# A change to a kernel

A Trainium2 kernel in raw Bass. Each change is traced through the code before it is run; then its result is given, and at the end why.

## The inputs

From the reference program:

~~~python
D_MODEL = 1024
BATCH = 1
SEQ = 1024
DEPTH = 1
MEM_LEN = 256
SB_HEADS = 8
SB_HEAD_DIM = D_MODEL // 16
SB_WIDTH = SB_HEADS * SB_HEAD_DIM
SB_BLOCK = 128
RET_HEADS = 4
RET_QK_DIM = D_MODEL // 8
RET_V_DIM = 2 * RET_QK_DIM
RET_QK_WIDTH = RET_HEADS * RET_QK_DIM
RET_V_WIDTH = RET_HEADS * RET_V_DIM
RET_CHUNK = 128
ROPE_BASE = 10000.0
N_BRANCHES = 2
OFF_SB_Q = 0
OFF_SB_K = OFF_SB_Q + SB_WIDTH
OFF_SB_V = OFF_SB_K + SB_WIDTH
OFF_RET_Q = OFF_SB_V + SB_WIDTH
OFF_RET_K = OFF_RET_Q + RET_QK_WIDTH
OFF_RET_V = OFF_RET_K + RET_QK_WIDTH
OFF_RET_G = OFF_RET_V + RET_V_WIDTH
OFF_GATE = OFF_RET_G + RET_V_WIDTH
IN_WIDTH = OFF_GATE + N_BRANCHES * D_MODEL
MEM_HEADS = 4
MEM_HEAD_DIM = D_MODEL // MEM_HEADS
FFN_HIDDEN = -(-8 * D_MODEL // (3 * 256)) * 256
DN_ALPHA = (2.0 * DEPTH) ** 0.25
DN_BETA = (8.0 * DEPTH) ** -0.25
LN_EPS = 1e-5
kernel_name = "hybrid_stickbreak_retention_deepnorm"
_drawn_inputs = setup_inputs
def setup_inputs(seed: int = 0) -> dict:
    key = jax.random.key(seed)
    ks = jax.random.split(key, 24)
    nrm = lambda k, shape: jax.random.normal(k, shape, jnp.float32)
    def dense(k, fan_in, fan_out, scale=1.0):
        return nrm(k, (DEPTH, fan_in, fan_out)) * (fan_in ** -0.5) * scale
    gain = lambda k: 1.0 + 0.02 * nrm(k, (DEPTH, D_MODEL))
    bias = lambda k, n: 0.02 * nrm(k, (DEPTH, n))
    col_scale = jnp.concatenate([
        jnp.ones((OFF_SB_V,), jnp.float32),
        jnp.full((SB_WIDTH,), DN_BETA, jnp.float32),
        jnp.ones((2 * RET_QK_WIDTH,), jnp.float32),
        jnp.full((RET_V_WIDTH,), DN_BETA, jnp.float32),
        jnp.ones((RET_V_WIDTH + N_BRANCHES * D_MODEL,), jnp.float32)])
    mem_kv_scale = jnp.concatenate([jnp.ones((D_MODEL,), jnp.float32),
                                    jnp.full((D_MODEL,), DN_BETA, jnp.float32)])
    return {
        "x": nrm(ks[0], (BATCH, SEQ, D_MODEL)),
        "mem": nrm(ks[1], (BATCH, MEM_LEN, D_MODEL)),
        "w_in": dense(ks[2], D_MODEL, IN_WIDTH) * col_scale,
        "b_gate": bias(ks[3], N_BRANCHES * D_MODEL),
        "w_sb_o": dense(ks[4], SB_WIDTH, D_MODEL),
        "w_ret_o": dense(ks[5], RET_V_WIDTH, D_MODEL),
        "w_mix_o": dense(ks[6], D_MODEL, D_MODEL, DN_BETA),
        "ln1_g": gain(ks[7]),
        "ln1_b": bias(ks[8], D_MODEL),
        "w_mem_q": dense(ks[9], D_MODEL, D_MODEL),
        "w_mem_kv": dense(ks[10], D_MODEL, 2 * D_MODEL) * mem_kv_scale,
        "w_mem_o": dense(ks[11], D_MODEL, D_MODEL, DN_BETA),
        "ln2_g": gain(ks[12]),
        "ln2_b": bias(ks[13], D_MODEL),
        "w_ffn_in": dense(ks[14], D_MODEL, 2 * FFN_HIDDEN, DN_BETA),
        "w_ffn_out": dense(ks[15], FFN_HIDDEN, D_MODEL, DN_BETA),
        "ln3_g": gain(ks[16]),
        "ln3_b": bias(ks[17], D_MODEL),
    }
def setup_inputs(seed=0):
    import zlib
    import numpy as np
    out = dict(_drawn_inputs(seed))
    spreads = {}
    factors = {'b_gate': 38.346,
     'ln1_g': 7.769,
     'ln1_b': 8.092,
     'ln2_g': 7.929,
     'ln2_b': 7.542,
     'ln3_g': 8.162,
     'ln3_b': 8.212}
    for name, (base, spread) in spreads.items():
        noise = np.random.default_rng([zlib.crc32(name.encode()), seed]).standard_normal(out[name].shape)
        drawn = base * np.exp(spread * noise) if base else spread * noise
        out[name] = __import__('jax').numpy.asarray(drawn.astype(out[name].dtype))
    for name, factor in factors.items():
        out[name] = (out[name] * factor).astype(out[name].dtype)
    return out
~~~

## The kernel

This version passes the check below. Parts that the changes do not touch are left out, as marked.

~~~python
from contextlib import ExitStack
import numpy as np
import concourse.bass as bass
from concourse import mybir
ALU = mybir.AluOpType
ACT = mybir.ActivationFunctionType
F32 = mybir.dt.float32
F32R = mybir.dt.float32r
AX_X = mybir.AxisListType.X
P = 128
D = 1024
SEQ = 1024
HALF = 512
KT = D // P
MEM = 256
# ... lines 16 to 18 left out
RET_HEADS, RET_QK, RET_V = 4, 128, 256
RET_WIDTH = RET_HEADS * RET_V
MEM_HEADS, MEM_DIM = 4, 256
# ... lines 22 to 24 left out
ALPHA = 2.0 ** 0.25
EPS = 1e-5
# ... lines 27 to 30 left out
BLK_GATE_SB, BLK_GATE_RET = 36, 44
CH_RET, CH_GRET, CH_SB, CH_GSB, CH_MIX, CH_MEM, CH_MO, CH_FFN = 0, 24, 40, 56, 64, 72, 96, 104
U_RET, U_GRET, U_SB, U_GSB, U_MIX, U_MEM, U_MO, U_FFN = 0, 40, 56, 136, 148, 156, 180, 188
# ... lines 34 to 39 stand in the diff
        def sem(name):
            return ctx.enter_context(nc.semaphore(name))
        def sb(stack, name, shape, dt=F32):
            return stack.enter_context(nc.sbuf_tensor(name, shape, dt))
        x_hi = sb(ctx, "x_hi", [P, KT, SEQ], F32R)
        x_lo = sb(ctx, "x_lo", [P, KT, SEQ], F32R)
        acc = sb(ctx, "acc", [P, KT, SEQ])
# ... lines 47 to 49 left out
        par = sb(ctx, "par", [P, 64])
# ... lines 51 to 53 left out
        ln_ones = sb(ctx, "ln_ones", [P, P], F32R)
# ... lines 55 to 70 left out
        with ExitStack() as st:
# ... lines 72 to 84 left out
            with ExitStack() as s2:
                sbo_hi, sbo_lo = sb(s2, "sbo_hi", [P, 4, SEQ], F32R), sb(s2, "sbo_lo", [P, 4, SEQ], F32R)
                gate_sb = sb(s2, "gate_sb", [P, 2, SEQ])
# ... lines 88 to 96 stand in the diff
            y_out = sb(st, "y_out", [P, KT, SEQ])
        with ExitStack() as st:
            mem_raw = sb(st, "mem_raw", [P, KT, MEM])
            mem_hi, mem_lo = sb(st, "mem_hi", [P, KT, MEM], F32R), sb(st, "mem_lo", [P, KT, MEM], F32R)
            mk_hi, mk_lo = sb(st, "mk_hi", [P, 2, MEM], F32R), sb(st, "mk_lo", [P, 2, MEM], F32R)
            mv_T = sb(st, "mv_T", [P, 2, MEM])
# ... lines 103 to 110 stand in the diff
                pT_hi = [sb(s2, f"pT_hi{hf}", [P, 2, HALF], F32R) for hf in range(2)]
                pT_lo = [sb(s2, f"pT_lo{hf}", [P, 2, HALF], F32R) for hf in range(2)]
                neg_max, row_sum, inv_sum = ([sb(s2, f"{n}{hf}", [P, 4]) for hf in range(2)]
                                             for n in ("neg_max", "row_sum", "inv_sum"))
        unit = ctx.enter_context(nc.psum_tensor("unit", [P, 2, SEQ], F32))
        aux = ctx.enter_context(nc.psum_tensor("aux", [P, 4, HALF], F32))
        w_loaded = [sem(f"w_loaded{s}") for s in range(2)]
        w_hi_done, w_split, chunk_started = sem("w_hi_done"), sem("w_split"), sem("chunk_started")
# ... lines 119 to 122 left out
        unit_ready = sem("unit_ready")
        unit_drained = [sem(f"unit_drained{s}") for s in range(2)]
# ... lines 125 to 137 left out
        sqkv_hi, stick_scanned, w_ready, wt_ready, wt_hi, wt_split, sbo_ready, sbo_stored = (
            sem(n) for n in ("sqkv_hi", "stick_scanned", "w_ready", "wt_ready", "wt_hi", "wt_split",
                             "sbo_ready", "sbo_stored"))
        sbo_hi_done, sbo_split, branch_summed = sem("sbo_hi_done"), sem("sbo_split"), sem("branch_summed")
        mem_loaded, mem_hi_done, mem_split = sem("mem_loaded"), sem("mem_hi_done"), sem("mem_split")
        mkq_hi, s_ready, max_ready, neg_ready, exp_done, inv_ready, prob_ready = (
# ... lines 144 to 157 stand in the diff
        def _(sp):
            sp.dma_start(ident[:], consts[0]).then_inc(consts_loaded, 16)
            sp.dma_start(causal[:], consts[1]).then_inc(consts_loaded, 16)
            sp.dma_start(par[:], params).then_inc(consts_loaded, 16)
# ... lines 162 to 168 left out
            for s in range(2):
                sp.dma_start(w_raw[:, s, :], stream8[s]).then_inc(w_loaded[s], 16)
            stream(stream8, 2, 2, 140, 8 * P)
# ... lines 172 to 181 stand in the diff
                with pool.Fori(0, count // 2) as i:
                    for s in range(2):
                        c = i * 2 + (chunk + s)
                        pool.wait_ge(w_loaded[s], i * 16 + (chunk // 2 + 1) * 16)
                        pool.wait_ge(chunk_started, c)
                        pool.tensor_tensor(w_hi[s][:, 0:width], w_raw[:, s, 0:width], one[:].to_broadcast([P, width]),
                                           ALU.mult).then_inc(w_hi_done, 1)
                        pool.wait_ge(w_hi_done, c + 1)
                        pool.tensor_tensor(w_lo[s][:, 0:width], w_raw[:, s, 0:width], f32(w_hi[s][:, 0:width]),
                                           ALU.subtract).then_inc(w_split, 1)
            pool.memset(one[:], 1.0).then_inc(one_ready, 1)
            pool.wait_ge(one_ready, 1)
            for s in range(2):
# ... lines 195 to 198 left out
                pool.tensor_tensor(w_lo[s][:], w_raw[:, s, :], f32(w_hi[s][:]), ALU.subtract).then_inc(w_split, 1)
            def single(c):
                s = c % 2
                pool.wait_ge(w_loaded[s], (c // 2 + 1) * 16)
                pool.wait_ge(chunk_started, c)
                pool.tensor_tensor(w_hi[s][:], w_raw[:, s, :], one[:].to_broadcast([P, D]), ALU.mult
# ... lines 205 to 227 stand in the diff
                pe.matmul(out, l_hi, r_lo, start=start, stop=False, skip_group_check=True)
                pe.matmul(out, l_hi, r_hi, start=False, stop=False, skip_group_check=True)
                return pe.matmul(out, l_lo, r_hi, start=False, stop=stop, skip_group_check=True)
# ... lines 231 to 242 stand in the diff
                    for j, (out, cols) in enumerate(outs):
# ... lines 244 to 250 stand in the diff
                        last = pe.matmul(out, w_lo[s][:, wk], hi[:, k, cols], start=False, stop=(k == kts - 1),
                                         skip_group_check=True)
                return last
            def halves(u):
                return [(u[:, h * HALF:(h + 1) * HALF], slice(h * HALF, (h + 1) * HALF)) for h in range(2)]
# ... lines 256 to 395 left out
            with pe.Fori(0, 2) as i:
                for c in range(2):
                    u = free_unit(U_GSB, GU, i, c)
                    project(i * 4 + (CH_GSB + c), c, halves(u), x_hi, x_lo).then_inc(unit_ready, 1)
                for c in range(2):
                    for j in range(2):
# ... lines 402 to 442 stand in the diff
                        t = pe.transpose(aux[:, mt, dt * P:(dt + 1) * P], mv_T[:, dt, mt * P:(mt + 1) * P], ident[:])
                t.then_inc(turn_ready, 1)
            def mem_head(h, more):
# ... lines 446 to 486 left out
                if more:
                    mem_chunk(h + 1, 3, u, 1).then_inc(unit_ready, 1)
                values(1, 3 if more else 1)
                if more:
                    mem_queries(h + 1, 4, free_unit(base, XU, h, 4))
# ... lines 492 to 516 stand in the diff
                chunk, first = chunk + 8, first + 8
        @block.scalar
        def _(act):
# ... lines 520 to 556 left out
                def deviation(hf):
                    act.wait_ge(norm_ready, h * 2 + (hf + 1))
                    act.wait_ge(r_rstd_ready, h * 2 + hf)
                    act.activation(r_mean2[:], aux[:, 2, :], ACT.Square).then_inc(r_mean_sq, 1)
                    act.wait_ge(r_var, h * 2 + (hf + 1))
                    act.activation(r_mean2[:], r_rstd[:], ACT.Sqrt).then_inc(r_std, 1)
# ... lines 563 to 590 left out
            with act.Fori(0, SB_PAIRS // 2) as i:
                for pp in range(2):
# ... lines 593 to 618 left out
                    for s in range(19):
# ... lines 620 to 631 left out
                        for hf, k in gate_pieces(s - 1):
                            if k == KT - 1:
                                act.wait_ge(gate_half_ready, count(2, hf + 1))
                                act.activation(early_gate[:, bass.ds(i * 2 + pp, 1), hf * HALF:(hf + 1) * HALF
                                                          ].rearrange("p a t -> p (a t)"), aux[:, 3, :], ACT.Sigmoid,
                                               bias=par[:, bass.ds(i * 4 + (50 + pp), 1)]).then_inc(gate_half_made, 1)
# ... lines 638 to 640 left out
            with act.Fori(0, 2) as i:
                for j in range(2):
                    act.wait_ge(unit_ready, i * GU + (U_GSB + j + 1))
                    act.wait_ge(branch_summed, i * 4)
                    act.activation(gate_sb[:, j, :], unit[:, j, :], ACT.Sigmoid,
                                   bias=par[:, bass.ds(i * 4 + (48 + j), 1)]).then_inc(unit_drained[j], 1)
            def split_a(m, before, value):
# ... lines 648 to 695 stand in the diff
                act.wait_ge(unit_ready, h * XU + k)
                act.activation(mk_hi[:], mem_unit(0), ACT.Copy, scale=MEM_DIM ** -0.5).then_inc(mkq_hi, 1)
            def mem_values(h, k, s):
                act.wait_ge(unit_ready, h * XU + k)
                act.activation(mv_T[:], mem_unit(s), ACT.Copy).then_inc(unit_drained[s], 1)
# ... lines 701 to 707 stand in the diff
            def mem_head(h, more):
                base = U_MEM + 5
                def exponent(hf):
# ... lines 711 to 731 left out
                store(0, 1 if more else 0)
                if more:
                    mem_values(h, base + 2, 0)
# ... lines 735 to 748 stand in the diff
                with act.Fori(0, kts) as j:
                    act.wait_ge(unit_ready, j * 2 + (first + 1))
                    act.activation(silu_h[:], unit[:, 0, :], ACT.Silu).then_inc(unit_drained[0], 1)
                    act.wait_ge(unit_drained[1], j + (first // 2 + 1))
                    act.activation(a_hi[:, bass.ds(j, 1), :].rearrange("p a t -> p (a t)"), hidden[:], ACT.Copy
# ... lines 754 to 760 stand in the diff
            dve.memset(f32(ret_ones[:]), 1.0 / RET_V).then_inc(consts_ready, 1)
            dve.memset(f32(ln_ones[:]), 1.0 / D)
            dve.wait_ge(consts_loaded, 48)
# ... lines 764 to 894 left out
            with dve.Fori(0, 2) as i:
                for g in range(2):
                    for j in range(2):
# ... lines 898 to 907 left out
                        dve.tensor_tensor(r, r, gate, ALU.add).then_inc(branch_summed, 1)
            def split_a(m):
                for k in range(KT):
                    dve.wait_ge(m.a_hi, k + 1)
# ... lines 912 to 966 stand in the diff
                                  ALU.subtract).then_inc(mem_split, 4)
            def keys(h):
                dve.wait_ge(mkq_hi, h * 3 + 1)
                dve.scalar_tensor_tensor(out=mk_lo[:], in0=unit[:, 0, :].rearrange("p (a t) -> p a t", a=2)[:, :, 0:MEM],
                                         scalar=MEM_DIM ** -0.5, in1=f32(mk_hi[:]), op0=ALU.mult, op1=ALU.subtract
                                         ).then_inc(unit_drained[0], 1)
            def queries_and_v(h):
                dve.wait_ge(mkq_hi, h * 3 + 2)
                dve.tensor_tensor(mq_lo[:, 0, :], unit[:, 0, :], f32(mq_hi[:, 0, :]), ALU.subtract
                                  ).then_inc(unit_drained[0], 1)
                dve.wait_ge(turn_hi, h * 3 + 1)
                dve.tensor_tensor(mv_lo[:], aux[:, 0:2, 0:MEM_DIM], f32(mv_hi[:]), ALU.subtract).then_inc(turn_split, 1)
                dve.wait_ge(mkq_hi, h * 3 + 3)
                dve.tensor_tensor(mq_lo[:, 1, :], unit[:, 1, :], f32(mq_hi[:, 1, :]), ALU.subtract
                                  ).then_inc(unit_drained[1], 1)
            def mem_head(h, more):
# ... lines 983 to 1007 left out
                probabilities(1)
                split_p(0)
# ... lines 1010 to 1023 stand in the diff
                with dve.Fori(0, kts) as j:
                    dve.wait_ge(unit_ready, j * 2 + (first + 2))
                    dve.wait_ge(unit_drained[0], j + (first // 2 + 1))
                    dve.wait_ge(hid_lo, j + tiles)
                    dve.tensor_tensor(hidden[:], unit[:, 1, :], silu_h[:], ALU.mult).then_inc(unit_drained[1], 1)
                    dve.wait_ge(hid_hi, j + (tiles + 1))
                    dve.tensor_tensor(a_lo[:, bass.ds(j, 1), :].rearrange("p a t -> p (a t)"), hidden[:],
                                      f32(a_hi[:, bass.ds(j, 1), :].rearrange("p a t -> p (a t)")), ALU.subtract
                                      ).then_inc(hid_lo, 1)
# ... lines 1033 to 1039 stand in the diff
    q0 = max(hf * HALF, kb * P)
    return hf, kb, q0, (hf + 1) * HALF - q0
def stick_step(s):
# ... lines 1043 to 1050 left out
def weight_streams(w_in, w_sb_o, w_ret_o, w_mix_o, w_mem_q, w_mem_kv, w_mem_o, w_ffn_in, w_ffn_out):
    win, kv, q = blocks_of(w_in), blocks_of(w_mem_kv), blocks_of(w_mem_q)
    ret_o, sb_o, ffn_in, ffn_out = blocks_of(w_ret_o), blocks_of(w_sb_o), blocks_of(w_ffn_in), blocks_of(w_ffn_out)
    eight, seven = [], []
# ... lines 1055 to 1061 left out
        eight += [win[BLK_SB_Q + p], win[BLK_SB_V + p], win[BLK_SB_K + p], win[gate]]
    for n in range(0, KT, 4):
        eight += [win[BLK_GATE_SB + n], win[BLK_GATE_SB + n + 1],
# ... lines 1065 to 1071 stand in the diff
        for j in range(j0, j0 + kts):
            eight += [ffn_in[j], ffn_in[FFN_TILES + j]]
        (eight if kts == 8 else seven).extend(ffn_out[n][:, j0:j0 + kts] for n in range(KT))
# ... lines 1075 to 1077 left out
def rope_tables():
    half = RET_QK // 2
# ... lines 1080 to 1096 left out
    eight, seven = weight_streams(*(np.asarray(w)[0] for w in (
        w_in, w_sb_o, w_ret_o, w_mix_o, w_mem_q, w_mem_kv, w_mem_o, w_ffn_in, w_ffn_out)))
# ... lines 1099 to 1111 left out
    args.append(nc.dram_tensor("outT", (D, SEQ), F32, kind="ExternalOutput").ap())
# ... lines 1113 to 1115 left out
~~~

## The check

Each version is built for the chip and then run in the instruction-level simulator with its race detector on. The run must end, and the outputs must be finite and agree with the reference within bounds. A version can fail by a data race, a semaphore race, a deadlock, NaN or inf, wrong values, a read of memory that it has not written, or a refusal by the build. The simulator fills memory that was never written with NaN and refuses most reads of bytes that still belong to an earlier tile.

## Change 1, to the kernel above

~~~diff
--- before.py
+++ after.py
@@ -34,6 +34,8 @@
 RU, SU, GU, XU = 10, 20, 6, 6
 def f32(ap):
     return ap.bitcast(F32)
+def half(hf):
+    return slice(hf * HALF, (hf + 1) * HALF)
 def layer_program(nc, xT, memT, stream8, stream7, params, rope, consts, outT):
     ctx = ExitStack()
     with ctx:
@@ -88,9 +90,10 @@
         with ExitStack() as st:
             a_hi, a_lo = sb(st, "a_hi", [P, KT, SEQ], F32R), sb(st, "a_lo", [P, KT, SEQ], F32R)
             with ExitStack() as s2:
-                st_hi, st_lo = sb(s2, "st_hi", [P, HALF], F32R), sb(s2, "st_lo", [P, HALF], F32R)
-                sqr = sb(s2, "sqr", [P, HALF])
-                sqr_hi, sqr_lo = sb(s2, "sqr_hi", [P, HALF], F32R), sb(s2, "sqr_lo", [P, HALF], F32R)
+                st_hi, st_lo, sqr_hi, sqr_lo = ([sb(s2, f"{n}{hf}", [P, HALF], F32R) for hf in range(2)]
+                                                for n in ("st_hi", "st_lo", "sqr_hi", "sqr_lo"))
+                sqr = [sb(s2, f"sqr{hf}", [P, HALF]) for hf in range(2)]
+            with ExitStack() as s2:
                 silu_h = sb(s2, "silu_h", [P, SEQ])
                 hidden = sb(s2, "hidden", [P, SEQ])
         with ExitStack() as st:
@@ -103,8 +106,8 @@
             mv_hi, mv_lo = sb(st, "mv_hi", [P, 2, MEM_DIM], F32R), sb(st, "mv_lo", [P, 2, MEM_DIM], F32R)
             with ExitStack() as s2:
                 ln_mean2, ln_rstd = sb(s2, "ln_mean2", [P, SEQ]), sb(s2, "ln_rstd", [P, SEQ])
-                ln_t = sb(s2, "ln_t", [P, 2, SEQ])
-                ln_x = sb(s2, "ln_x", [P, 2, SEQ])
+                ln_t = sb(s2, "ln_t", [P, 4, HALF])
+                ln_x = sb(s2, "ln_x", [P, 4, HALF])
             with ExitStack() as s2:
                 mq_hi, mq_lo = sb(s2, "mq_hi", [P, 2, SEQ], F32R), sb(s2, "mq_lo", [P, 2, SEQ], F32R)
                 prob = [sb(s2, f"prob{hf}", [P, 4, MEM]) for hf in range(2)]
@@ -144,14 +147,16 @@
             sem(n) for n in ("mkq_hi", "s_ready", "max_ready", "neg_ready", "exp_done", "inv_ready", "prob_ready"))
         turn_ready, turn_hi, turn_split = sem("turn_ready"), sem("turn_hi"), sem("turn_split")
         silu_read, hid_hi, hid_lo = sem("silu_read"), sem("hid_hi"), sem("hid_lo")
-        y_ready, out_stored = sem("y_ready"), sem("out_stored")
+        scaled_odd, y_ready, out_stored = sem("scaled_odd"), sem("y_ready"), sem("out_stored")
         class Norm:
             def __init__(self, tag):
-                (self.a_hi, self.a_split, self.summed, self.stat_hi, self.stat_sq, self.sqr_hi, self.stat_split, self.sums_taken,
-                 self.mean_sq, self.var, self.std, self.rstd, self.centered, self.scaled, self.affine, self.hi,
-                 self.done) = (sem(f"{tag}_{n}") for n in (
-                     "a_hi", "a_split", "summed", "stat_hi", "stat_sq", "sqr_hi", "stat_split", "sums_taken", "mean_sq", "var",
-                     "std", "rstd", "centered", "scaled", "affine", "hi", "done"))
+                (self.a_hi, self.a_split, self.summed, self.first_half, self.added, self.last_summed, self.stat_hi,
+                 self.stat_sq, self.sqr_hi, self.stat_split, self.sums_taken, self.mean_sq, self.var, self.std,
+                 self.rstd, self.centered, self.scaled, self.affine, self.hi, self.done) = (
+                    sem(f"{tag}_{n}") for n in (
+                        "a_hi", "a_split", "summed", "first_half", "added", "last_summed", "stat_hi", "stat_sq",
+                        "sqr_hi", "stat_split", "sums_taken", "mean_sq", "var", "std", "rstd", "centered", "scaled",
+                        "affine", "hi", "done"))
         n1, n2, n3 = Norm("n1"), Norm("n2"), Norm("n3")
         block = ctx.enter_context(nc.Block())
         @block.sync
@@ -172,10 +177,11 @@
             stream(stream7, 0, 142, 8, 7 * P)
             stream(stream8, 142, 150, 14, 8 * P)
             stream(stream7, 8, 164, 8, 7 * P)
-            for k in range(KT):
-                sp.wait_ge(y_ready, k + 1)
-                sp.dma_start(outT[k * P:(k + 1) * P, :], y_out[:, k, :]).then_inc(out_stored, 16)
-            sp.wait_ge(out_stored, 16 * KT)
+            for q in range(2 * KT):
+                hf, k = divmod(q, KT)
+                sp.wait_ge(y_ready, q + 1)
+                sp.dma_start(outT[k * P:(k + 1) * P, half(hf)], y_out[:, k, half(hf)]).then_inc(out_stored, 16)
+            sp.wait_ge(out_stored, 16 * 2 * KT)
         @block.gpsimd
         def _(pool):
             def split(chunk, count, width):
@@ -205,23 +211,30 @@
                                    ).then_inc(w_hi_done, 1)
                 pool.wait_ge(w_hi_done, c + 1)
                 pool.tensor_tensor(w_lo[s][:], w_raw[:, s, :], f32(w_hi[s][:]), ALU.subtract).then_inc(w_split, 1)
-            def normed_lo(m):
-                for k in range(KT):
-                    pool.wait_ge(m.hi, k + 1)
-                    pool.tensor_tensor(x_lo[:, k, :], ln_x[:, k % 2, :], f32(x_hi[:, k, :]), ALU.subtract
+            def normed_lo(m, qs):
+                for q in qs:
+                    hf, k = divmod(q, KT)
+                    pool.wait_ge(m.hi, q + 1)
+                    pool.tensor_tensor(x_lo[:, k, half(hf)], ln_x[:, q % 4, :], f32(x_hi[:, k, half(hf)]), ALU.subtract
                                        ).then_inc(m.done, 1)
-            split(2, CH_MEM + 2, 8 * P)
-            single(CH_MEM + 4)
-            normed_lo(n1)
-            single(CH_MEM + 5)
-            split(CH_MEM + 6, CH_FFN - CH_MEM - 6, 8 * P)
-            single(CH_FFN)
-            normed_lo(n2)
-            single(CH_FFN + 1)
+            split(2, CH_MEM, 8 * P)
+            normed_lo(n1, range(3))
+            single(CH_MEM + 2)
+            normed_lo(n1, range(3, KT))
+            single(CH_MEM + 3)
+            normed_lo(n1, range(KT, 2 * KT))
+            split(CH_MEM + 4, CH_FFN + 2 - CH_MEM - 4, 8 * P)
+            normed_lo(n2, range(2 * KT))
             split(CH_FFN + 2, 142 - CH_FFN - 2, 8 * P)
             split(142, 8, 7 * P)
             split(150, 14, 8 * P)
             split(164, 8, 7 * P)
+            for q in range(1, 2 * KT, 2):
+                hf = q // KT
+                pool.wait_ge(n3.centered, q + 1)
+                pool.wait_ge(n3.rstd, hf + 1)
+                pool.tensor_tensor(ln_t[:, q % 4, :], ln_t[:, q % 4, :], ln_rstd[:, half(hf)], ALU.mult
+                                   ).then_inc(scaled_odd, 1)
         @block.tensor
         def _(pe):
             def triple(out, l_hi, l_lo, r_hi, r_lo, start, stop):
@@ -231,12 +244,12 @@
             def free_unit(first, per, i, k):
                 pe.wait_ge(unit_drained[k % 2], i * (per // 2) + (first // 2 + k // 2))
                 return unit[:, k % 2, :]
-            def project(chunk, s, outs, hi, lo, kts=KT, w0=0, arrived=None, mid=None):
+            def project(chunk, s, outs, hi, lo, kts=KT, w0=0, arrived=None, before=0, mid=None, begins=True):
                 pe.wait_ge(w_split, chunk + 1)
                 last = None
                 for k in range(kts):
                     if arrived:
-                        pe.wait_ge(arrived, k + 1)
+                        pe.wait_ge(arrived, before + k + 1)
                     if mid and k == kts // 2:
                         mid()
                     wk = slice((w0 + k) * P, (w0 + k + 1) * P)
@@ -244,7 +257,7 @@
                         first = k == 0
                         x = pe.matmul(out, w_hi[s][:, wk], lo[:, k, cols], start=first, stop=False,
                                       skip_group_check=True)
-                        if k == 0 and j == 0 and w0 == 0:
+                        if k == 0 and j == 0 and w0 == 0 and begins:
                             x.then_inc(chunk_started, 1)
                         pe.matmul(out, w_hi[s][:, wk], hi[:, k, cols], start=False, stop=False,
                                   skip_group_check=True)
@@ -402,41 +415,62 @@
                         u = free_unit(U_GSB, GU, i, 2 + 2 * c + j)
                         project(i * 4 + (CH_GSB + 2 + c), c, halves(u), sbo_hi, sbo_lo, kts=4, w0=4 * j,
                                 arrived=sbo_split).then_inc(unit_ready, 1)
-            def residual(m, chunk, first, kts, arrived, stats):
-                def sums(count, half, n0, n7):
+            def residual(m, chunk, first, kts, arrived, stats, next_chunk=False):
+                def sums(count, hf, n0, n7, counts_chunk=False):
                     pe.wait_ge(m.stat_split, count)
                     for b, (hi, lo) in enumerate(((st_hi, st_lo), (sqr_hi, sqr_lo))):
-                        pe.matmul(aux[:, 2 * b + half, :], ln_ones[:], lo[:], start=n0, stop=False,
-                                  skip_group_check=True)
-                        x = pe.matmul(aux[:, 2 * b + half, :], ln_ones[:], hi[:], start=False, stop=n7,
+                        x = pe.matmul(aux[:, 2 * b + hf, :], ln_ones[:], lo[hf][:], start=n0, stop=False,
+                                      skip_group_check=True)
+                        if counts_chunk and b == 0:
+                            x.then_inc(chunk_started, 1)
+                        x = pe.matmul(aux[:, 2 * b + hf, :], ln_ones[:], hi[hf][:], start=False, stop=n7,
                                       skip_group_check=True)
                     x.then_inc(m.sums_taken, 1)
-                def body(i, is_first):
-                    for j in range(2):
-                        mid = None
-                        if stats and (j or not is_first):
-                            def mid(j=j):
-                                sums(i * 4 + (1 if j else -1), 0, bool(is_first and j), False)
-                        u = free_unit(first, 2, i, j)
-                        last = project(i * 2 + (chunk + j), j, halves(u), a_hi, a_lo, kts=kts, arrived=arrived, mid=mid)
-                        last.then_inc(unit_ready, 1)
-                        if mid:
-                            sums(i * 4 + (2 if j else 0), 1, bool(is_first and j), False)
+                def block(i, j, is_first=False):
+                    mid = None
+                    if stats and (j or not is_first):
+                        def mid():
+                            sums(i * 4 + (1 if j else -1), 0, is_first, False)
+                    u = free_unit(first, 2, i, j)
+                    last = project(i * 2 + (chunk + j), j, halves(u), a_hi, a_lo, kts=kts, arrived=arrived, mid=mid)
+                    last.then_inc(unit_ready, 1)
+                    if mid:
+                        sums(i * 4 + (2 if j else 0), 1, is_first, False)
                 if not stats:
                     with pe.Fori(0, 4) as i:
-                        body(i, False)
+                        for j in range(2):
+                            block(i, j)
                     return
-                body(0, True)
-                with pe.Fori(1, 4) as i:
-                    body(i, False)
-                sums(15, 0, False, True)
+                for j in range(2):
+                    block(0, j, True)
+                with pe.Fori(1, 3) as i:
+                    for j in range(2):
+                        block(i, j)
+                block(3, 0)
+                halves_u = halves(free_unit(first, 2, 3, 1))
+                project(chunk + 7, 1, halves_u[0:1], a_hi, a_lo, kts=kts, mid=lambda: sums(13, 0, False, False)
+                        ).then_inc(m.first_half, 1)
+                project(chunk + 7, 1, halves_u[1:2], a_hi, a_lo, kts=kts, mid=lambda: sums(14, 1, False, False),
+                        begins=False).then_inc(unit_ready, 1)
+                sums(15, 0, False, True, counts_chunk=next_chunk)
                 sums(16, 1, False, True)
-            residual(n1, CH_MIX, U_MIX, KT, n1.a_split, True)
-            def mem_chunk(h, c, u, j):
+            residual(n1, CH_MIX, U_MIX, KT, n1.a_split, True, next_chunk=True)
+            def mem_chunk(h, c, u, j, begins=True):
                 return project(h * 6 + (CH_MEM + c), c % 2, [(u[:, j * HALF:j * HALF + MEM], slice(0, MEM))],
-                               mem_hi, mem_lo)
-            def mem_queries(h, c, u, arrived=None):
-                project(h * 6 + (CH_MEM + c), c % 2, halves(u), x_hi, x_lo, arrived=arrived).then_inc(unit_ready, 1)
+                               mem_hi, mem_lo, begins=begins)
+            def mem_queries(h, c, u):
+                project(h * 6 + (CH_MEM + c), c % 2, halves(u), x_hi, x_lo).then_inc(unit_ready, 1)
+            def as_normed(m, chunk, first, begins=True):
+                for hf in range(2):
+                    for c in range(2):
+                        k = (first + c) % 2
+                        if hf == 0:
+                            pe.wait_ge(unit_drained[k], (first + c) // 2)
+                        x = project(chunk + c, c, [(unit[:, k, half(hf)], half(hf))], x_hi, x_lo,
+                                    arrived=m.done if c == 0 else None, before=hf * KT,
+                                    begins=hf == 1 if c else hf == 0 and begins)
+                        if hf:
+                            x.then_inc(unit_ready, 1)
             def turn_mem_v():
                 for dt in range(2):
                     for mt in range(2):
@@ -492,25 +526,27 @@
                     turn_mem_v()
                     mem_queries(h + 1, 5, free_unit(base, XU, h, 5))
             pe.wait_ge(mem_split, KT)
-            for k in range(2):
-                u = free_unit(U_MEM, XU, 0, k)
-                mem_chunk(0, 2 * k, u, 0)
-                mem_chunk(0, 2 * k + 1, u, 1).then_inc(unit_ready, 1)
-            mem_queries(0, 4, free_unit(U_MEM, XU, 0, 2), n1.done)
-            pe.wait_ge(unit_drained[1], U_MEM // 2 + 1)
+            u = free_unit(U_MEM, XU, 0, 0)
+            mem_chunk(0, 0, u, 0, begins=False)
+            mem_chunk(0, 1, u, 1).then_inc(unit_ready, 1)
+            as_normed(n1, CH_MEM + 2, U_MEM + 1)
+            u = free_unit(U_MEM, XU, 0, 3)
+            mem_chunk(0, 4, u, 0)
+            mem_chunk(0, 5, u, 1).then_inc(unit_ready, 1)
+            pe.wait_ge(unit_drained[1], U_MEM // 2 + 2)
             turn_mem_v()
-            mem_queries(0, 5, free_unit(U_MEM, XU, 0, 3))
             with pe.Fori(0, MEM_HEADS - 1) as h:
                 mem_head(h, True)
             mem_head(MEM_HEADS - 1, False)
-            residual(n2, CH_MO, U_MO, KT, n2.a_split, True)
+            residual(n2, CH_MO, U_MO, KT, n2.a_split, True, next_chunk=True)
             chunk, first, tiles = CH_FFN, U_FFN, 0
             for part, kts in enumerate(FFN_PARTS):
-                with pe.Fori(0, kts) as j:
+                if part == 0:
+                    as_normed(n2, chunk, first, begins=False)
+                with pe.Fori(0 if part else 1, kts) as j:
                     for g in range(2):
                         u = free_unit(first, 2, j, g)
-                        project(j * 2 + (chunk + g), g, halves(u), x_hi, x_lo,
-                                arrived=n2.done if part == 0 and g == 0 else None).then_inc(unit_ready, 1)
+                        project(j * 2 + (chunk + g), g, halves(u), x_hi, x_lo).then_inc(unit_ready, 1)
                 chunk, first, tiles = chunk + 2 * kts, first + 2 * kts, tiles + kts
                 pe.wait_ge(hid_lo, tiles)
                 residual(n3, chunk, first, kts, None, part == 2)
@@ -648,48 +684,75 @@
                 for k in range(KT):
                     act.wait_ge(before, value(k))
                     act.activation(a_hi[:, k, :], acc[:, k, :], ACT.Copy).then_inc(m.a_hi, 1)
-            def statistics(m, first, by_drain):
-                with act.Fori(0, KT // 2) as i:
+            def statistics(m, first, by_drain, between=None):
+                def half_block(i, j, hf):
+                    r = acc[:, bass.ds(i * 2 + j, 1), half(hf)].rearrange("p a t -> p (a t)") if not isinstance(i, int) else \
+                        acc[:, 6 + j, half(hf)]
+                    act.wait_ge(m.sums_taken, i * 4 + 2 * j)
+                    act.activation(st_hi[hf][:], r, ACT.Copy).then_inc(m.stat_hi, 1)
+                    act.activation(sqr[hf][:], r, ACT.Square).then_inc(m.stat_sq, 1)
+                def block(i, j):
+                    if by_drain:
+                        act.wait_ge(unit_drained[j], i + (first // 2 + 1))
+                    else:
+                        act.wait_ge(m.summed, i * 2 + (j + 1))
+                    for hf in range(2):
+                        half_block(i, j, hf)
+                def mean_square(hf):
+                    act.wait_ge(m.sums_taken, 2 * KT - 1 + hf)
+                    act.activation(ln_mean2[:, half(hf)], aux[:, hf, :], ACT.Square).then_inc(m.mean_sq, 1)
+                def root(hf):
+                    act.wait_ge(m.var, hf + 1)
+                    act.activation(ln_mean2[:, half(hf)], ln_rstd[:, half(hf)], ACT.Sqrt).then_inc(m.std, 1)
+                with act.Fori(0, KT // 2 - 1) as i:
                     for j in range(2):
-                        if by_drain:
-                            act.wait_ge(unit_drained[j], i + (first // 2 + 1))
+                        block(i, j)
+                block(3, 0)
+                act.wait_ge(m.last_summed, 1)
+                half_block(3, 1, 0)
+                if between:
+                    between[0]()
+                mean_square(0)
+                if by_drain:
+                    act.wait_ge(unit_drained[1], first // 2 + 4)
+                else:
+                    act.wait_ge(m.last_summed, 2)
+                half_block(3, 1, 1)
+                root(0)
+                mean_square(1)
+                if between:
+                    between[1]()
+                root(1)
+            def layer_norm(m, which, between=None):
+                for q in range(2 * KT):
+                    hf, k = divmod(q, KT)
+                    if between and q in between:
+                        between[q]()
+                    g, b = par[:, 16 * which + k:16 * which + k + 1], par[:, 16 * which + 8 + k:16 * which + 9 + k]
+                    if which == 2:
+                        if q % 2:
+                            act.wait_ge(scaled_odd, q // 2 + 1)
                         else:
-                            act.wait_ge(m.summed, i * 2 + (j + 1))
-                        for hf in range(2):
-                            r = acc[:, bass.ds(i * 2 + j, 1), hf * HALF:(hf + 1) * HALF].rearrange("p a t -> p (a t)")
-                            act.wait_ge(m.sums_taken, i * 4 + (2 * j + hf))
-                            act.activation(st_hi[:], r, ACT.Copy).then_inc(m.stat_hi, 1)
-                            act.activation(sqr[:], r, ACT.Square).then_inc(m.stat_sq, 1)
-            def deviation_ln(m):
-                act.wait_ge(m.sums_taken, 2 * KT)
-                act.activation(ln_mean2[:], aux[:, 0:2, :].rearrange("p b t -> p (b t)"), ACT.Square
-                               ).then_inc(m.mean_sq, 1)
-                act.wait_ge(m.var, 1)
-                act.activation(ln_mean2[:], ln_rstd[:], ACT.Sqrt).then_inc(m.std, 1)
-            def layer_norm(m, which, between=None):
-                for k in range(KT):
-                    if between and k in between:
-                        between[k]()
-                    g, b = par[:, 16 * which + k:16 * which + k + 1], par[:, 16 * which + 8 + k:16 * which + 9 + k]
-                    act.wait_ge(m.scaled, k + 1)
-                    if which == 2:
-                        act.activation(y_out[:, k, :], ln_t[:, k % 2, :], ACT.Identity, scale=g, bias=b
+                            act.wait_ge(m.scaled, q // 2 + 1)
+                        act.activation(y_out[:, k, half(hf)], ln_t[:, q % 4, :], ACT.Identity, scale=g, bias=b
                                        ).then_inc(y_ready, 1)
                         continue
-                    if k >= 2:
-                        act.wait_ge(m.done, k - 1)
-                    act.activation(ln_x[:, k % 2, :], ln_t[:, k % 2, :], ACT.Identity, scale=g, bias=b
+                    act.wait_ge(m.scaled, q + 1)
+                    if q >= 4:
+                        act.wait_ge(m.done, q - 3)
+                    act.activation(ln_x[:, q % 4, :], ln_t[:, q % 4, :], ACT.Identity, scale=g, bias=b
                                    ).then_inc(m.affine, 1)
-                    act.wait_ge(m.affine, k + 1)
-                    act.activation(x_hi[:, k, :], ln_x[:, k % 2, :], ACT.Copy).then_inc(m.hi, 1)
+                    act.wait_ge(m.affine, q + 1)
+                    act.activation(x_hi[:, k, half(hf)], ln_x[:, q % 4, :], ACT.Copy).then_inc(m.hi, 1)
             split_a(n1, branch_summed, lambda k: k + 1)
-            statistics(n1, U_MIX, False)
-            act.wait_ge(unit_ready, U_MIX + KT)
-            act.dma_start(mem_raw[:], memT.rearrange("(a p) t -> p a t", p=P)).then_inc(mem_loaded, 16)
-            deviation_ln(n1)
-            act.wait_ge(mem_loaded, 16)
-            for k in range(0, KT, 4):
-                act.activation(mem_hi[:, k:k + 4, :], mem_raw[:, k:k + 4, :], ACT.Copy).then_inc(mem_hi_done, 4)
+            def load_memory():
+                act.wait_ge(unit_ready, U_MIX + KT)
+                act.dma_start(mem_raw[:], memT.rearrange("(a p) t -> p a t", p=P)).then_inc(mem_loaded, 16)
+            def split_memory():
+                act.wait_ge(mem_loaded, 16)
+                for k in range(0, KT, 4):
+                    act.activation(mem_hi[:, k:k + 4, :], mem_raw[:, k:k + 4, :], ACT.Copy).then_inc(mem_hi_done, 4)
+            statistics(n1, U_MIX, False, (load_memory, split_memory))
             def mem_unit(s):
                 return unit[:, s, :].rearrange("p (a t) -> p a t", a=2)[:, :, 0:MEM]
             def keys(h, k):
@@ -701,7 +764,7 @@
             def queries_and_v(h, k):
                 act.wait_ge(unit_ready, h * XU + k)
                 act.activation(mq_hi[:, 0, :], unit[:, 0, :], ACT.Copy).then_inc(mkq_hi, 1)
-                act.wait_ge(turn_ready, h * 3 + (1 if k == U_MEM + 3 else 4))
+                act.wait_ge(turn_ready, h * 3 + 4)
                 act.activation(mv_hi[:], aux[:, 0:2, 0:MEM_DIM], ACT.Copy).then_inc(turn_hi, 1)
                 act.wait_ge(unit_ready, h * XU + (k + 1))
                 act.activation(mq_hi[:, 1, :], unit[:, 1, :], ACT.Copy).then_inc(mkq_hi, 1)
@@ -735,14 +798,18 @@
                 store(1, 3 if more else 1)
                 if more:
                     queries_and_v(h, base + 4)
-            layer_norm(n1, 0, {3: lambda: keys(0, U_MEM + 1), 6: lambda: mem_values(0, U_MEM + 2, 1)})
-            queries_and_v(0, U_MEM + 3)
+            layer_norm(n1, 0, {6: lambda: keys(0, U_MEM + 1)})
+            for k in range(2):
+                act.wait_ge(unit_ready, U_MEM + k + 2)
+                act.activation(mq_hi[:, k, :], unit[:, 1 - k, :], ACT.Copy).then_inc(mkq_hi, 1)
+            mem_values(0, U_MEM + 4, 1)
+            act.wait_ge(turn_ready, 1)
+            act.activation(mv_hi[:], aux[:, 0:2, 0:MEM_DIM], ACT.Copy).then_inc(turn_hi, 1)
             with act.Fori(0, MEM_HEADS - 1) as h:
                 mem_head(h, True)
             mem_head(MEM_HEADS - 1, False)
             split_a(n2, unit_drained[1], lambda k: U_MO // 2)
             statistics(n2, U_MO, False)
-            deviation_ln(n2)
             layer_norm(n2, 1)
             first, tiles = U_FFN, 0
             for part, kts in enumerate(FFN_PARTS):
@@ -754,7 +821,6 @@
                                    ).then_inc(hid_hi, 1)
                 first, tiles = first + 2 * kts + 8, tiles + kts
             statistics(n3, first - 8, True)
-            deviation_ln(n3)
             layer_norm(n3, 2)
         @block.vector
         def _(dve):
@@ -912,55 +978,87 @@
                     dve.tensor_tensor(a_lo[:, k, :], acc[:, k, :], f32(a_hi[:, k, :]), ALU.subtract
                                       ).then_inc(m.a_split, 1)
             def residual(m, first, add_x, stats):
-                with dve.Fori(0, 4) as i:
+                def stat_split(r, hf, c):
+                    dve.wait_ge(m.stat_sq, c)
+                    dve.tensor_tensor(st_lo[hf][:], r, f32(st_hi[hf][:]), ALU.subtract)
+                    dve.tensor_copy(sqr_hi[hf][:], sqr[hf][:]).then_inc(m.sqr_hi, 1)
+                    dve.wait_ge(m.sqr_hi, c)
+                    dve.tensor_tensor(sqr_lo[hf][:], sqr[hf][:], f32(sqr_hi[hf][:]), ALU.subtract
+                                      ).then_inc(m.stat_split, 1)
+                def block(i, j):
+                    r, xh, xl = (t[:, bass.ds(i * 2 + j, 1), :].rearrange("p a t -> p (a t)") if not isinstance(i, int)
+                                 else t[:, 2 * i + j, :] for t in (acc, x_hi, x_lo))
+                    dve.wait_ge(unit_ready, i * 2 + (first + j + 1))
+                    if add_x:
+                        dve.scalar_tensor_tensor(out=r, in0=f32(xh), scalar=ALPHA, in1=unit[:, j, :], op0=ALU.mult,
+                                                 op1=ALU.add).then_inc(unit_drained[j], 1)
+                        dve.wait_ge(unit_drained[j], i + (first // 2 + 1))
+                        dve.scalar_tensor_tensor(out=r, in0=f32(xl), scalar=ALPHA, in1=r, op0=ALU.mult, op1=ALU.add
+                                                 ).then_inc(m.summed, 1)
+                    else:
+                        dve.tensor_tensor(r, r, unit[:, j, :], ALU.add).then_inc(unit_drained[j], 1)
+                    if stats:
+                        for hf in range(2):
+                            stat_split(r[:, half(hf)], hf, i * 4 + (2 * j + hf + 1))
+                def variance(hf):
+                    dve.wait_ge(m.mean_sq, hf + 1)
+                    dve.scalar_tensor_tensor(out=ln_rstd[:, half(hf)], in0=aux[:, 2 + hf, :], scalar=EPS,
+                                             in1=ln_mean2[:, half(hf)], op0=ALU.add, op1=ALU.subtract
+                                             ).then_inc(m.var, 1)
+                if not stats:
+                    with dve.Fori(0, 4) as i:
+                        for j in range(2):
+                            block(i, j)
+                    return
+                with dve.Fori(0, 3) as i:
                     for j in range(2):
-                        n = i * 2 + j
-                        r = acc[:, bass.ds(n, 1), :].rearrange("p a t -> p (a t)")
-                        dve.wait_ge(unit_ready, i * 2 + (first + j + 1))
-                        if add_x:
-                            xh = f32(x_hi[:, bass.ds(n, 1), :].rearrange("p a t -> p (a t)"))
-                            xl = f32(x_lo[:, bass.ds(n, 1), :].rearrange("p a t -> p (a t)"))
-                            dve.scalar_tensor_tensor(out=r, in0=xh, scalar=ALPHA, in1=unit[:, j, :], op0=ALU.mult,
-                                                     op1=ALU.add).then_inc(unit_drained[j], 1)
-                            dve.wait_ge(unit_drained[j], i + (first // 2 + 1))
-                            dve.scalar_tensor_tensor(out=r, in0=xl, scalar=ALPHA, in1=r, op0=ALU.mult, op1=ALU.add
-                                                     ).then_inc(m.summed, 1)
+                        block(i, j)
+                block(3, 0)
+                for hf in range(2):
+                    r, u = acc[:, 7, half(hf)], unit[:, 1, half(hf)]
+                    if hf:
+                        dve.wait_ge(unit_ready, first + KT)
+                    else:
+                        dve.wait_ge(m.first_half, 1)
+                    if add_x:
+                        x = dve.scalar_tensor_tensor(out=r, in0=f32(x_hi[:, 7, half(hf)]), scalar=ALPHA, in1=u,
+                                                     op0=ALU.mult, op1=ALU.add)
+                        if hf:
+                            x.then_inc(unit_drained[1], 1)
+                            dve.wait_ge(unit_drained[1], first // 2 + 4)
                         else:
-                            dve.tensor_tensor(r, r, unit[:, j, :], ALU.add).then_inc(unit_drained[j], 1)
-                        if not stats:
-                            continue
-                        for hf in range(2):
-                            c = i * 4 + (2 * j + hf + 1)
-                            dve.wait_ge(m.stat_sq, c)
-                            dve.tensor_tensor(st_lo[:], r[:, hf * HALF:(hf + 1) * HALF], f32(st_hi[:]), ALU.subtract)
-                            dve.tensor_copy(sqr_hi[:], sqr[:]).then_inc(m.sqr_hi, 1)
-                            dve.wait_ge(m.sqr_hi, c)
-                            dve.tensor_tensor(sqr_lo[:], sqr[:], f32(sqr_hi[:]), ALU.subtract).then_inc(m.stat_split, 1)
-            def center(m, k):
-                dve.tensor_tensor(ln_t[:, k % 2, :], acc[:, k, :], aux[:, 0:2, :].rearrange("p b t -> p (b t)"),
-                                  ALU.subtract).then_inc(m.centered, 1)
-            def deviation(m):
-                dve.wait_ge(m.mean_sq, 1)
-                dve.scalar_tensor_tensor(out=ln_rstd[:], in0=aux[:, 2:4, :].rearrange("p b t -> p (b t)"), scalar=EPS,
-                                         in1=ln_mean2[:], op0=ALU.add, op1=ALU.subtract).then_inc(m.var, 1)
-                center(m, 0)
-                center(m, 1)
-                dve.wait_ge(m.std, 1)
-                dve.reciprocal(ln_rstd[:], ln_mean2[:]).then_inc(m.rstd, 1)
-                dve.wait_ge(m.rstd, 1)
+                            x.then_inc(m.added, 1)
+                            dve.wait_ge(m.added, 1)
+                        dve.scalar_tensor_tensor(out=r, in0=f32(x_lo[:, 7, half(hf)]), scalar=ALPHA, in1=r,
+                                                 op0=ALU.mult, op1=ALU.add).then_inc(m.last_summed, 1)
+                    else:
+                        dve.tensor_tensor(r, r, u, ALU.add).then_inc(unit_drained[1] if hf else m.last_summed, 1)
+                    if hf:
+                        variance(0)
+                    stat_split(r, hf, 15 + hf)
+                deviation(m, 0)
+                variance(1)
+            def deviation(m, hf):
+                dve.wait_ge(m.std, hf + 1)
+                dve.reciprocal(ln_rstd[:, half(hf)], ln_mean2[:, half(hf)]).then_inc(m.rstd, 1)
             def layer_norm(m, last, between=None):
-                for k in range(KT):
-                    if between and k in between:
-                        between[k]()
-                    t = ln_t[:, k % 2, :]
-                    if k >= 2:
-                        dve.wait_ge(y_ready if last else m.affine, k - 1)
-                        center(m, k)
-                    dve.wait_ge(m.centered, k + 1)
-                    dve.tensor_tensor(t, t, ln_rstd[:], ALU.mult).then_inc(m.scaled, 1)
+                for q in range(2 * KT):
+                    hf, k = divmod(q, KT)
+                    if between and q in between:
+                        between[q]()
+                    if q == KT:
+                        deviation(m, 1)
+                    t = ln_t[:, q % 4, :]
+                    if q >= 4:
+                        dve.wait_ge(y_ready if last else m.affine, q - 3)
+                    dve.tensor_tensor(t, acc[:, k, half(hf)], aux[:, hf, :], ALU.subtract).then_inc(m.centered, 1)
+                    if last and q % 2:
+                        continue
+                    dve.wait_ge(m.centered, q + 1)
+                    dve.wait_ge(m.rstd, hf + 1)
+                    dve.tensor_tensor(t, t, ln_rstd[:, half(hf)], ALU.mult).then_inc(m.scaled, 1)
             split_a(n1)
             residual(n1, U_MIX, True, True)
-            deviation(n1)
             for k in range(0, KT, 4):
                 dve.wait_ge(mem_hi_done, k + 4)
                 dve.tensor_tensor(mem_lo[:, k:k + 4, :], mem_raw[:, k:k + 4, :], f32(mem_hi[:, k:k + 4, :]),
@@ -1010,14 +1108,18 @@
                 split_p(1)
                 if more:
                     queries_and_v(h + 1)
-            layer_norm(n1, False, {4: lambda: keys(0)})
-            queries_and_v(0)
+            layer_norm(n1, False, {7: lambda: keys(0)})
+            for k in range(2):
+                dve.wait_ge(mkq_hi, k + 2)
+                dve.tensor_tensor(mq_lo[:, k, :], unit[:, 1 - k, :], f32(mq_hi[:, k, :]), ALU.subtract
+                                  ).then_inc(unit_drained[1 - k], 1)
+            dve.wait_ge(turn_hi, 1)
+            dve.tensor_tensor(mv_lo[:], aux[:, 0:2, 0:MEM_DIM], f32(mv_hi[:]), ALU.subtract).then_inc(turn_split, 1)
             with dve.Fori(0, MEM_HEADS - 1) as h:
                 mem_head(h, True)
             mem_head(MEM_HEADS - 1, False)
             split_a(n2)
             residual(n2, U_MO, True, True)
-            deviation(n2)
             layer_norm(n2, False)
             first, tiles = U_FFN, 0
             for part, kts in enumerate(FFN_PARTS):
@@ -1033,7 +1135,6 @@
                 first, tiles = first + 2 * kts, tiles + kts
                 residual(n3, first, part == 0, part == 2)
                 first += 8
-            deviation(n3)
             layer_norm(n3, True)
 def ret_tile(t):
     hf, kb = (0, t) if t < 4 else (1, t - 4)
@@ -1065,7 +1166,9 @@
                   np.concatenate([sb_o[n], sb_o[n + 1]], 1), np.concatenate([sb_o[n + 2], sb_o[n + 3]], 1)]
     eight += list(blocks_of(w_mix_o))
     for h in range(MEM_HEADS):
-        eight += [kv[2 * h], kv[2 * h + 1], kv[KT + 2 * h], kv[KT + 2 * h + 1], q[2 * h], q[2 * h + 1]]
+        k_h, v_h, q_h = kv[2 * h:2 * h + 2], kv[KT + 2 * h:KT + 2 * h + 2], q[2 * h:2 * h + 2]
+        for w in (k_h, v_h, q_h) if h else (k_h, q_h, v_h):
+            eight += list(w)
     eight += list(blocks_of(w_mem_o))
     j0 = 0
     for kts in FFN_PARTS:
~~~

### Trace

1. Hunks in order.
- `half(hf)` helper.
- `st_hi/st_lo/sqr_hi/sqr_lo/sqr` become one [P,512] tensor per half; `silu_h`, `hidden` move to a new scope over the same bytes.
- `ln_t`, `ln_x` become [P,4,HALF], same size.
- New semaphores `scaled_odd`, `first_half`, `added`, `last_summed`.
- SP stores 16 half-tiles on `y_ready`.
- Pool: `normed_lo` per q, new split order, odd-q scaling for n3.
- `project` gains `before`, `begins`.
- PE `residual` splits block 7 in halves; `as_normed`; head 0 order K, Q, V; FFN j=0 through `as_normed`.
- ACT `statistics` absorbs the deviation and the memory load; `layer_norm` per q; head 0 prologue.
- DVE counterparts; weight stream reorder for h=0.

2. Aliasing. The scopes close in turn, so `a_hi`, `y_out` and `mem_raw` appear to start at the same offset. In the first scope `a_hi`/`a_lo` take 0–64 KiB; stat buffers take 10×2 = 20 KiB (64–84); `silu_h`, `hidden` now 64–72. In the memory scope: `mem_raw` 0–8, `mem_hi` 8–16, `mem_lo` 16–24, `mk_hi/lo` 24–28, `mv_T` 28–30, `mv_hi/lo` 30–34, `ln_mean2` 34–38, `ln_rstd` 38–42, `ln_t` 42–50, `ln_x` 50–58. So `ln_mean2` and `ln_rstd` lie inside `a_lo` (32–64 KiB, 4 KiB per k). The line placing `y_out` differs between hunk context and listing; either way it is 32 KiB and this offset depends on left-out lines 72–84 only through the common base. Peak of the first scope goes from 82 KiB to 84 KiB, a small growth.

3. Do `ln_mean2`/`ln_rstd` get written while PE still reads `a_lo`? ACT `mean_square(0)` waits `sums_taken >= 15`. `sums(15, …)` is issued after both halves of chunk+7, and the Trainium skill, page "TensorE: Matmul & The Clock Gate", states matmuls end in program order. All `a_lo` reads have finished. `load_memory` waits `unit_ready >= U_MIX + KT`, the second half's last matmul, so `mem_raw` over `a_hi` is covered too.

4. `silu_h`/`hidden` over the stat buffers. `silu_h` (64–68) covers `st_hi[0..1]`, `hidden` covers `st_lo[0..1]`. First `silu_h` write waits `unit_ready` from `as_normed(n2)`, behind `sums(16)` on PE. For n3, ACT's `st_hi` write follows `unit_drained[j]` of a block PE began after `pe.wait_ge(hid_lo, tiles)`; `hid_lo` follows ACT's `hidden` read and DVE's `silu_h` read. Ordered by that chain.

5. `sums_taken` schedule. PE order of `stat_split` waits: 1,2 (i=0,j=1), 3,4,5,6 (i=1), 7..10, 11,12 (`block(3,0)`), 13..16. With `block(0, j, True)`, j=0 has no mid, j=1 starts all four `aux` banks. ACT `half_block` waits `sums_taken >= 4i+2j` for both halves. For block n, hf=1 writes stat c=2n+2 and needs the sum of c−2=2n taken: 2n, met exactly. hf=0 needs 2n−1, covered. Deadlock? Block 1 on ACT needs sums 2, issued after block 1's project and needing `stat_split` 2 from block 0 only. Last trip: `half_block(3,1,·)` waits 14; sum 14 is the mid of the second-half project, needing `stat_split` 14, which DVE gives in `block(3,0)`. No cycle. `acc[:, 6 + j]` matches i=3.

6. Tail order. ACT: stat 15, `load_memory`, `mean_square(0)` (sums 15), wait `last_summed` 2, stat 16, `root(0)`, `mean_square(1)`. DVE: hf0 add, `stat_split` 15, hf1 add after `unit_ready`, `variance(0)` (needs `mean_sq` 1, which needs only stat 15), `stat_split` 16, `deviation(0)`, `variance(1)`. Each wait has an earlier producer. For n3, `last_summed` 1 and `unit_drained[1] >= first//2+4` match the `add_x=False` branch.

7. PSUM banks in the tail. `unit[:,1,half 0]` (bank 2) is read by DVE while PE writes bank 3; different banks. aux banks: ACT reads aux 0 after sums 15; PE's sums 16 writes aux 1, 3; DVE `variance(0)` reads aux 2 after `mean_sq` 1. ACT reads aux 1 (`mean_square(1)`) before DVE, which waits `mean_sq` 2 in `variance(1)` ahead of any centering. No two engines share a bank unordered.

8. `chunk_started`. Pool overwrites slot s for chunk c at `chunk_started >= c`, meaning chunk c−1 began and c−2 finished. Chunk CH_MIX+7 counts at its first half; that frees slot 0, and it reads slot 1. `sums(15, counts_chunk)` counts CH_MEM (72) after chunk 71 ends, freeing slot 1; `mem_chunk(0,0,begins=False)` skips its count. In `as_normed(n1)`: c=0 counts at hf=0 (value 75, releases chunk 75's split after 73). c=1 counts at hf=1, after chunk 74's second half, releasing 76 into slot 0. Chunk 76 then releases 77 after 75's last use. For n2, `begins=False` with the count moved into `sums(15)` gives the same totals.

9. Pool order against PE. `split(2, 72)` covers chunks 2..73. `normed_lo` q0–2, `single(74)` needs count 74 (chunk 73 begun, needs `mem_split`, given by DVE before `layer_norm`). q3–7, `single(75)` needs chunk 74 begun, needing `done` 1. q8–15 follow. While pool stalls, ACT waits `done >= q−3`; `keys` at ACT q=6 needs `unit_ready` 157 from chunk 73, independent. PE's c=1 waits `unit_drained[0] >= 79`, from DVE `keys(0)` at q=7, reached after `affine` 3. `split(76, 30)` ends at 105, needing count 105 from `sums(15)` of n2, before `normed_lo(n2)`; that sum does not need `done`.

10. Unit accounting. U_MEM=156: K in unit 0 (ready 157); `as_normed` first=157: c=0 in unit 1 waits `drained[1] >= 78`, c=1 in unit 0 waits 79; ready 158, 159. ACT reads `unit[:, 1−k]` at 158, 159, matching. DVE drains 1 then 0: 79, 80. V uses `free_unit(…,3)`: unit 1, wait 79; ready 160; `mem_values` drains to 80; PE waits `U_MEM//2+2` = 80. End totals are 80/80 and ready 160, as in the old order. `mkq_hi` 1,2,3 keep their meaning. `mem_head` internals are left out.

11. `mq_hi` aliases `ln_mean2`.. `ln_x` bytes. ACT writes it after `unit_ready` 158, which follows `done` 16, so all `ln_t`, `ln_rstd`, `ln_x` uses ended. `turn_mem_v` writes aux 0/1 later still, after all centering reads.

12. `layer_norm`. Slot q%4 reuse: DVE waits `affine`/`y_ready >= q−3`; ACT waits `done >= q−3`. `deviation(m,1)` at q=8 waits `std` 2; `root(1)` waits `var` 2; `mean_square(1)` and `root(1)` are chained through `var`. `root(0)` overwrites half 0 only after `var` 1. The `x_hi` overwrite follows DVE's residual reads via `scaled`. For n3: even q counts `scaled` q//2+1, odd q `scaled_odd` q//2+1; pool waits `centered` q+1 and `rstd`. Pool operands `ln_t`, `ln_rstd` are SBUF. `y_out` over `a_hi` is written after sums 15.

13. FFN j=0. `as_normed(n2, 104, 188)`: both units wait drained 94, ready 189 (unit 0), 190 (unit 1), as ACT and DVE expect; `Fori(1, kts)` resumes at chunk 106.

14. Weighing. No count mismatch, cycle or unordered alias appears in the printed lines. The riskiest new access is `mean_square(0)` writing `ln_mean2` over `a_lo`, closed by `act.wait_ge(m.sums_taken, 2 * KT - 1 + hf)`. The forecast is a pass, with residual risk from left-out lines.

Verdict before the run: it passes the check (chance of passing: 66 in 100).

### Result

The version passed the check.

## Why change 1 passed

A near version failed with a data race:

~~~text
RaceCondition: Single-core race (core 0)
WRITE(w_hi0) without proper synchronization with prior op READ(w_hi0) which is PE instruction #5714, but this WRITE is only synchronized with PE instructions through #5689.
Prior Instruction I-3401 :  PE Matmult out=[dt.float32@unit_set+1536:[[2048, 128], [1, 512]]] in=[dt.float32r@x_hi_set+512:[[8192, 128], [1, 512]], dt.float32r@w_hi0_set:[[1024, 128], [1, 128]]] start_tensor_calc=False stop_tensor_calc=False tile_size=(128, 128) tile_position=(0, 0) 
[cut]
~~~

From that version to this one:

~~~diff
--- before.py
+++ after.py
@@ -469,5 +469,5 @@
                         x = project(chunk + c, c, [(unit[:, k, half(hf)], half(hf))], x_hi, x_lo,
                                     arrived=m.done if c == 0 else None, before=hf * KT,
-                                    begins=hf == 0 and (c == 1 or begins))
+                                    begins=hf == 1 if c else hf == 0 and begins)
                         if hf:
                             x.then_inc(unit_ready, 1)
~~~

The fragile place is reuse of the two weight slots. The rule comes from the code: Pool overwrites `w_hi[s]` for chunk c after `pool.wait_ge(chunk_started, c)`, so that count may arrive only once chunk c−2 is fully read. One `project` used to read a chunk for both halves, so the next chunk's first matmul was a safe signal. `as_normed` visits each chunk twice: 74, 75, 74, 75.

`begins=hf == 1 if c else hf == 0 and begins` puts count 76 on chunk 75's second visit, after chunk 74's last read. The Trainium skill, page "TensorE: Matmul & The Clock Gate", states that matmuls end in program order.

The near version's `hf == 0 and (c == 1 or begins)` raised 76 at chunk 75's first visit. The message's matmul writes `unit_set+1536` (unit 1, second half) from `x_hi_set+512` and `w_hi0`: chunk 74, hf=1, k=0, in `as_normed(n1, …)`. The message cuts the write, but by the code it is chunk 76's split: later writes of slot 0 wait for counts raised after that read. #5689 is likely the counting matmul: a visit has 8×3 = 24 matmuls, so #5714 is the second of the next visit, the `x_hi` one. On a chip (not run) those reads could get chunk 76's weights.

The trace in hindsight. Step 8 decided it: c=1 counts "after chunk 74's second half, releasing 76 into slot 0".

Step 2 is false in "The line placing `y_out` differs between hunk context and listing": they agree, the hunk ends on the `with ExitStack() as st:` that holds `y_out`. Step 11 is false in "`mq_hi` aliases `ln_mean2`.. `ln_x` bytes": its 8 KiB (34–42) cover only `ln_mean2` and `ln_rstd`.

Step 14 ranked `mean_square(0)` riskiest; the near run failed at `chunk_started`. Offsets in steps 2–4 and 11 were inferred from scope order; step 10 rested on left-out `mem_head` lines. The pass shows that the simulator found no fault there; it does not confirm the offsets.

To carry over. When a change splits one pass over a double-buffered weight slot into interleaved visits, list the visits in order and check that the matmul whose increment releases the slot is the last one that reads it or a later one; the next chunk's first matmul may come too early.
